# A change to a kernel

A Trainium2 kernel in Tile. Each change is traced through the code before it is run; then its result is given, and at the end why.

## The inputs

From the reference program:

~~~python
D_MODEL = 1024
BATCH = 1
SEQ = 1024
DEPTH = 1
GRID_W = 64
CTX_LEN = 256
N_DIR = 2
S5_WIDTH = 1024
S5_GROUP = 16
S5_GROUPS = S5_WIDTH // S5_GROUP
S5_STATE = 64
S5_DT_MIN = 1e-3
S5_DT_MAX = 1e-1
RWKV_WIDTH = 1024
RWKV_HEAD = 64
RWKV_HEADS = RWKV_WIDTH // RWKV_HEAD
LORA_W = 64
LORA_A = 64
LORA_G = 128
RWKV_COLS = 3 * RWKV_WIDTH + LORA_W + LORA_A + LORA_G
RWKV_SPLITS = (RWKV_WIDTH, 2 * RWKV_WIDTH, 3 * RWKV_WIDTH, 3 * RWKV_WIDTH + LORA_W, 3 * RWKV_WIDTH + LORA_W + LORA_A)
N_IN = S5_WIDTH + RWKV_COLS + 2 * D_MODEL
D_FF = 2816
RMS_EPS = 1e-6
LNX_EPS = 64e-5
kernel_name = "hybrid_s5_rwkv7_convffn_prefix_dit"
_first_inputs = setup_inputs
_narrow_inputs = setup_inputs
~~~

The reference program's inputs, by name, type and shape:

~~~text
x: float32 [1, 1024, 1024]
c: float32 [1, 1024]
ctx: float32 [1, 256, 1024]
c_ctx: float32 [1024]
w_mod: float32 [1, 1024, 6144]
b_mod: float32 [1, 6144]
norm1_g: float32 [1, 1024]
norm2_g: float32 [1, 1024]
w_in: float32 [1, 1024, 6400]
s5_a_re: float32 [1, 2, 64, 64]
s5_a_im: float32 [1, 2, 64, 64]
s5_log_dt: float32 [1, 2, 64]
s5_b_re: float32 [1, 2, 64, 64, 16]
s5_b_im: float32 [1, 2, 64, 64, 16]
s5_c_re: float32 [1, 2, 64, 16, 64]
s5_c_im: float32 [1, 2, 64, 16, 64]
s5_d: float32 [1, 1024]
s5_glu_w: float32 [1, 1024, 2048]
rwkv_mu: float32 [1, 3328]
rwkv_w0: float32 [1, 2, 1024]
rwkv_w_up: float32 [1, 2, 64, 1024]
rwkv_a0: float32 [1, 2, 1024]
rwkv_a_up: float32 [1, 2, 64, 1024]
rwkv_g_up: float32 [1, 128, 1024]
rwkv_k_k: float32 [1, 1024]
rwkv_k_a: float32 [1, 1024]
rwkv_r_k: float32 [1, 2, 16, 64]
rwkv_lnx_g: float32 [1, 1024]
rwkv_lnx_b: float32 [1, 1024]
rwkv_w_out: float32 [1, 1024, 1024]
w_out: float32 [1, 1024, 1024]
ffn_w_up: float32 [1, 1024, 5632]
ffn_conv_w: float32 [1, 3, 5632]
ffn_conv_b: float32 [1, 5632]
ffn_w_down: float32 [1, 2816, 1024]
final_norm_g: float32 [1024]
~~~

## The kernel

This version passes the check below. Parts that the changes do not touch are left out, as marked.

~~~python
import heapq
import math
from contextlib import ExitStack
import numpy as np
import concourse.bass as bass
import concourse.tile as tile
from concourse import mybir
FT = mybir.dt.float32
FR = mybir.dt.float32r
I32 = mybir.dt.int32
AF = mybir.ActivationFunctionType
OP = mybir.AluOpType
# ... lines 13 to 16 left out
CTX = 256
LAT = 1024
T = CTX + LAT
# ... lines 20 to 22 left out
OFF = {}
for _n, _c in (("n1", 8), ("n2", 8), ("fin", 8), ("bmod", 48), ("mu", 26), ("w0", 16), ("a0", 16), ("kk", 8),
               ("ka", 8), ("rk", 16), ("lg", 8), ("lb", 8), ("cw", 132), ("cb", 44), ("c", 8), ("cc", 8)):
    OFF[_n] = _o
    _o += _c
NPAR = _o
class Env:
    pass
def pool(E, st, name, bufs=1, space=None, side=None):
    kw = {"space": space} if space is not None else {}
    if side:
        kw["side"] = side
    if space != MS.DRAM:
        kw["reuse_waits"] = "tile"
    return st.enter_context(E.tc.tile_pool(name=name, bufs=bufs, **kw))
def constants(E):
    nc, p = E.nc, E.const
    E.par_t = p.tile([128, NPAR], FT, name="par_t")
    nc.sync.dma_start(E.par_t, E.I["par"])
    E.par = lambda n, i: E.par_t[:, OFF[n] + i:OFF[n] + i + 1]
    E.ident = p.tile([128, 128], FT, name="ident")
    E.jp = p.tile([128, 128], FT, name="jp")
    nc.gpsimd.iota(E.jp, pattern=[[1, 128]], base=0, channel_multiplier=-1, allow_small_or_imprecise_dtypes=True)
    nc.vector.tensor_scalar(E.ident, E.jp, 0.0, None, op0=OP.is_equal)
    E.ones = p.tile([128, 128], FT, name="ones")
    nc.vector.memset(E.ones, 1.0)
    E.bones = p.tile([128, 128], FT, name="bones")
# ... lines 50 to 52 left out
    E.center = p.tile([128, 128], FT, name="center")
    nc.vector.scalar_tensor_tensor(E.center, E.bones, -1.0 / 64, E.ident, op0=OP.mult, op1=OP.add)
    E.omu = p.tile([128, 26], FT, name="omu")
    nc.vector.tensor_scalar(E.omu, E.par_t[:, OFF["mu"]:OFF["mu"] + 26], -1.0, 1.0, op0=OP.mult, op1=OP.add)
    E.half = p.tile([128, 48], FT, name="half")
    nc.vector.tensor_scalar(E.half[:, 0:32], E.par_t[:, OFF["w0"]:OFF["w0"] + 32], 0.5, None, op0=OP.mult)
    nc.vector.tensor_scalar(E.half[:, 32:48], E.par_t[:, OFF["rk"]:OFF["rk"] + 16], 0.5, None, op0=OP.mult)
    E.ka2 = p.tile([128, 8], FT, name="ka2")
    nc.vector.tensor_scalar(E.ka2, E.par_t[:, OFF["ka"]:OFF["ka"] + 8], -1.0, 2.0, op0=OP.mult, op1=OP.add)
    E.eps = p.tile([128, 5], FT, name="eps")
# ... lines 63 to 66 left out
    E.cond = E.const.tile([128, 8, 2], FT, name="cond")
    nc.scalar.activation(E.cond[:, :, 0], E.par_t[:, OFF["c"]:OFF["c"] + 8], AF.Silu)
    nc.scalar.activation(E.cond[:, :, 1], E.par_t[:, OFF["cc"]:OFF["cc"] + 8], AF.Silu)
    E.mod = E.const.tile([128, 48, 2], FT, name="mod")
def mod_set(E, wp, ps, s, nb=4):
    nc = E.nc
    pm = ps.tile([128, 512], FT, tag=E.dtag, name="pm")
    ms = wp.tile([128, 512], FT, tag="ms", name="ms", bufs=1)
    for q in range(4):
        for kh in (0, 4):
            w = wp.tile([128, 4, 512], FT, tag="wm", name="wm", bufs=nb)
            nc.sync.dma_start(w, E.I["wmod"][4 * s + q, :, kh:kh + 4])
            for k in range(4):
                nc.tensor.matmul(pm[32 * q:32 * q + 2, :], E.cond[:, kh + k, :], w[:, k, :], start=kh + k == 0,
                                 stop=kh + k == 7, tile_position=(0, 32 * q))
        nc.scalar.activation(ms[32 * q:32 * q + 2, :], pm[32 * q:32 * q + 2, :], AF.Copy)
    for q in range(4):
        pt = ps.tile([128, 4, 2], FT, tag=E.dtag, name="pmt")
        for i in range(4):
            nc.tensor.matmul(pt[:, i, :], ms[32 * q:32 * q + 2, 128 * i:128 * i + 128],
                             E.ident[32 * q:32 * q + 2, 32 * q:32 * q + 2], start=True, stop=True,
                             tile_position=(32 * q, 0))
        m0 = 16 * s + 4 * q
        bm = E.par_t[:, OFF["bmod"] + m0:OFF["bmod"] + m0 + 4]
        nc.vector.tensor_add(E.mod[:, m0:m0 + 4, :], pt, bm[:, :, None].to_broadcast([128, 4, 2]))
def inv_rms(E, wp, ps, x, n, out):
    nc = E.nc
    for t0 in range(0, n, 512):
        m = min(512, n - t0)
        pss = ps.tile([128, 512], FT, tag=E.dtag, name="pss")
        for k in range(8):
            sq = wp.tile([128, 512], FT, tag="sq", name="sq")
# ... lines 99 to 101 left out
def rsqrt(E, wp, src, out, scale, eps, lo=None, w=512):
    nc = E.nc
    m = src.shape[-1]
    v = wp.tile([128, w], FT, tag="sq", name="rs_v")[:, :m]
    y = wp.tile([128, w], FT, tag="rs_y", name="rs_y", bufs=1)[:, :m]
    if lo is None:
        nc.vector.tensor_scalar(v, src, scale, eps, op0=OP.mult, op1=OP.add)
    else:
        nc.vector.tensor_scalar(v, src, lo, None, op0=OP.max)
# ... lines 111 to 115 left out
def load_w(E, wp, src, n=1024):
# ... lines 117 to 125 left out
def dense(E, wp, ps, src, rhs, chunks, evac, nk=8):
    nc = E.nc
    hi, lo = load_w(E, wp, src)
    for t0, n in chunks:
# ... lines 130 to 137 left out
def stage_norm(E, hp, spc):
    nc = E.nc
    E.hh = hp.tile([128, 8, T], FR, name="hh")
    E.hl = hp.tile([128, 8, T], FR, name="hl")
    with ExitStack() as st:
        xp = pool(E, st, "xp")
        wp = pool(E, st, "wp0", 2)
        ps = E.ps
# ... lines 146 to 149 left out
        rs = xp.tile([128, T], FT, name="rs")
# ... lines 151 to 157 left out
        for t0, n in CH_ALL:
# ... lines 159 to 161 left out
        for t0, n in CH_ALL:
            c = slice(t0, t0 + n)
            for k in range(8):
                for i, (a, b) in ((1, (0, CTX)), (0, (CTX, T))):
                    a, b = max(a, t0), min(b, t0 + n)
                    if a < b:
                        nc.scalar.activation(x[:, k, a:b], x[:, k, a:b], AF.Identity, scale=g[:, k, i:i + 1],
                                             bias=E.mod[:, k, i:i + 1])
# ... lines 170 to 193 left out
    nc.vector.scalar_tensor_tensor(out, t, 1.0, q.bitcast(FT), op0=OP.add, op1=OP.mult)
def cmul(E, p, ar, ai, br, bi, cr, ci, shape, tag, neg_i=False):
# ... lines 196 to 207 left out
def s5_tables(E, sp, st):
# ... lines 209 to 214 left out
    for d in range(2):
        src = E.I["s5dt"][d:d + 1, :]
# ... lines 217 to 236 left out
    nc.scalar.activation(sh, th, AF.Sin, scale=0.5)
# ... lines 238 to 267 left out
    E.pin = sp.tile([128, 2, 8, G], FT, name="s5_pin")
    E.pout = sp.tile([128, 2, 8, G], FT, name="s5_pout")
# ... lines 270 to 282 left out
    E.s5dd = sp.tile([16, G], FT, name="s5_d")
# ... lines 284 to 296 left out
def s5_pow(E, sp, pw, x, g0, neg_i=False):
    sh = [128, 4, 8, 16]
    pv = [pw[:, r, :, g0:g0 + 4].rearrange("p s g -> p g s")[:, :, :, None].to_broadcast(sh) for r in range(2)]
    xv = [x[:, r][:, :, None, :].to_broadcast(sh) for r in range(2)]
    tr = sp.tile(sh, FT, tag="s5tr", name="s5tr")
# ... lines 302 to 304 left out
def s5_in(E, sp, ps, q):
    nc = E.nc
    S = sp.tile([128, 2, 16, 160], FT, tag="s5S", name="s5S", bufs=2)
    for i4 in range(4):
# ... lines 309 to 312 left out
        tr, ti = s5_pow(E, sp, E.pin, bb, g0)
        bt = sp.tile([128, 4, 2, 128], FT, tag="s5H", name="s5bt", bufs=3)
        for gp in range(2):
            pb = ps.tile([128, 2, 2, 128], FT, tag="ch", name="s5pb")
# ... lines 317 to 330 left out
def s5_scan(E, sp, S, q):
    nc = E.nc
    B = S.rearrange("p r g (k j) -> p r g k j", j=8)
# ... lines 334 to 354 left out
    E.cd = E.dram.tile([16, 128, 3, 512], FT, name="s5cd")
# ... lines 356 to 386 left out
def s5_out(E, sp, ps, S, q):
    nc = E.nc
    for i4 in range(4):
        g0 = 16 * q + 4 * i4
        M = sp.tile([128, 4, 128], FT, tag="s5tt", name="s5M")
# ... lines 392 to 400 left out
        py = ps.tile([128, 4, 128], FT, tag="ch", name="s5py")
# ... lines 402 to 414 left out
        nc.scalar.activation(t, t, AF.Tanh, scale=math.sqrt(2.0 / math.pi))
# ... lines 416 to 420 left out
def shift_lerp(E, m, raw, xs, lat_only):
    nc = E.nc
    def add(pa, pb, out, src):
        nc.vector.scalar_tensor_tensor(out, src, E.par_t[pa:pb, OFF["mu"] + m:OFF["mu"] + m + 1], out,
                                       op0=OP.mult, op1=OP.add)
    cuts = [0, 832, 1664, 2496, 3328]
    for qi in range(4):
        pa, pb = max(cuts[qi] - 128 * m, 0), min(cuts[qi + 1] - 128 * m, 128)
# ... lines 429 to 447 left out
def stage_a(E):
    nc = E.nc
    with ExitStack() as st:
# ... lines 451 to 454 left out
        ps = E.ps
# ... lines 456 to 459 left out
        E.u_load = u_load
# ... lines 461 to 476 left out
        def k_job(j):
# ... lines 478 to 480 left out
            rs = wp.tile([128, 320], FT, tag="kkr", name="kkr", bufs=1)
            for t0, n in [(i, 320) for i in range(0, T, 320)]:
                sq = wp.tile([128, 320], FT, tag="sq", name="sqk")
# ... lines 484 to 492 left out
        S = s5_in(E, sp, ps, 0)
        for q in range(4):
# ... lines 495 to 500 left out
            S = nxt
# ... lines 502 to 507 left out
        for j in range(8):
# ... lines 509 to 512 left out
            for i in range(0, 10, 4):
                pv = ps.tile([128, 4, 128], FT, tag="pz", name="pvt")
# ... lines 515 to 519 left out
            for c in (slice(0, CTX), slice(CTX, T)):
                src, dst = (E.vT_d[j, d, c].rearrange("t (h c) -> h t c", h=2) for d in range(2))
# ... lines 522 to 526 left out
    E.mask = p.tile([128, 64], FT, name="mask")
    for h in range(2):
        o = slice(64 * h, 64 * h + 64)
        nc.vector.tensor_scalar(E.mask[o], E.jp[o, o], 0.0, None, op0=OP.is_ge)
    E.m65 = p.tile([128, 4 * 65], FT, name="m65")
# ... lines 532 to 535 left out
OWN = (slice(0, 64), slice(64, 128))
# ... lines 537 to 546 left out
        self.eng, self.cost, self.emit = eng, cost, emit
        self.deps = [x for x in deps if x is not None]
        self.succ, self.due, self.take, self.give, self.ready = [], 1e9, None, None, 0.0
        self.cols, self.fill, self.tag, self.key = 0.0, None, None, False
LAG = {"p": 0.27, "a": 0.22, "v": 0.22, "g": 0.25, "s": 2.2, None: 0.0}
LX, LS = 0.0, 0.0
class Plan:
# ... lines 554 to 556 left out
    def add(self, eng, cost, deps, emit=None, take=None, give=None):
        n = Node(eng, cost * (PEF if eng == "p" else 1.0), deps, emit)
        n.take, n.give = take, give
        self.nodes.append(n)
        return n
    def order(self):
# ... lines 563 to 572 left out
        first = [n.due for n in nodes]
# ... lines 574 to 589 left out
        wait = {e: [] for e in LAG}
# ... lines 591 to 602 left out
        def arrive(n):
            heapq.heappush(wait[n.eng], (n.ready, seq[id(n)], n))
# ... lines 605 to 619 left out
        while True:
# ... lines 621 to 625 left out
            done = True
            while hot and hot[0][0] < now - 3.4:
                total -= hot.pop(0)[1]
            for e in heaps:
                w, h = wait[e], heaps[e]
# ... lines 631 to 635 left out
                if w:
                    nxt = min(nxt, w[0][0])
                    done = False
                if h or (e == "p" and fills):
                    done = False
# ... lines 641 to 695 left out
        self.plan, self.tile, self.users = plan, tile, []
    def renew(self):
        n = self.plan.add(None, 0.0, self.users)
        self.users = []
        return n
def prep_nodes(E, g, c0, d, k):
    nc, j, pl = E.nc, g.j, E.plan
# ... lines 703 to 707 left out
    t0 = 64 * c0
    if d == 1 and lat:
        t0 = CTX + T - t0 - n
    ts = slice(t0, t0 + n)
    bs = slice(t0 - CTX, t0 - CTX + n)
    o_ = (lambda t: t) if d == 0 else (lambda t: t[:, ::-1])
    blk = g.B[c0]
    lane = E.lanes[k % LANES]
    own = lane.renew()
    gates = [own, blk.gate, g.Lgate[bi], g.PCgate, g.wlload, E.wload]
    kk, kx, r, ta, P, PI, BK = (lane.tile[x] for x in ("kk", "kx", "r", "ta", "P", "PI", "BK"))
    Q, BT, L = blk.Q[:, d], blk.BT[:, d], batch(g.L[bi], bi)[:, d, i0:i0 + 4]
    RB = blk.RB[:, d] if lat else None
    use = []
    def op(eng, cost, deps, emit, **kw):
        x = pl.add(eng, cost, deps, emit, **kw)
        use.append(x)
        x.tag = (g.idx, c0, d)
        return x
    def dma(dst, src):
        return op("s", 0.5, [own], lambda: nc.sync.dma_start(dst, src))
    lkk, lkx = dma(kk, E.kk_d[j, :, ts]), dma(kx, E.k_d[j, :, ts])
    lr = dma(r, E.r_d[j, :, bs]) if lat else None
    ms = op("g", 0.1, [own], lambda: nc.gpsimd.memset(P[:, :, 0:1], 0.0))
    zn = op("p", 0.88, gates, None, take="F")
    zn.cols = 2048
# ... lines 734 to 736 left out
    zn.emit = z
    th = []
    for half in range(2):
        b = 16 * half + 8 * d + j
        def tanh(half=half, b=b):
            src = o_(E.ps(zn)[:, n * half:n * half + n])
            nc.scalar.activation(ta if half else P[:, :, 1:65], src if half else v3(src), AF.Tanh,
                                 bias=E.half[:, b:b + 1], scale=0.5)
        th.append(op("a", 0.36, [zn, ms], tanh, give=zn))
# ... lines 746 to 749 left out
    epi = op("a", 0.4, [scan], lambda: nc.scalar.activation(PI, P[:, :, 1:65], AF.Exp, scale=KAP,
                                                             bias=E.eps[:, 2:3]))
    ep = op("a", 0.31, [epi], lambda: nc.scalar.activation(P, P, AF.Exp, scale=-KAP))
    pc = op("g", 0.1, [ep], lambda: nc.gpsimd.tensor_copy(g.PC.tile[:, d, c0:c0 + nb], P[:, :, 64]))
    q = [op("v", 0.34, [ep, lkk], lambda o=OWN[e], e=e: nc.vector.scalar_tensor_tensor(
        Q[o, e, :, 0:64], v3(o_(kk))[o], -1.0, P[o, :, 0:64], op0=OP.mult, op1=OP.mult)) for e in range(2)]
    t1 = op("v", 0.34, [th[1]] + q, lambda: nc.vector.scalar_tensor_tensor(kk, o_(ta), 1.0, kk, op0=OP.add,
                                                                           op1=OP.mult))
    tid = op("g", 0.54, [t1], lambda: nc.gpsimd.tensor_scalar(ta, ta, E.par("ka", j), E.ka2[:, j:j + 1], op0=OP.mult,
                                                              op1=OP.add))
    tk = op("v", 0.34, [tid, lkx], lambda: nc.vector.tensor_mul(ta, ta, o_(kx)))
    bk = [op("v", 0.34, [t1, epi], lambda o=OWN[e], e=e: nc.vector.tensor_mul(
        BK[o, :, 128 * e:128 * e + 64], v3(o_(kk))[o], PI[o])) for e in range(2)]
    bkk = op("v", 0.34, [tk, epi], lambda: nc.vector.tensor_mul(BK[:, :, 64:128], v3(ta), PI))
    rq = []
    if lat:
        rq = [op("v", 0.34, [ep, lr], lambda o=OWN[e], e=e: nc.vector.tensor_mul(
            Q[o, e, :, 64:128], v3(o_(r))[o], P[o, :, 1:65])) for e in range(2)]
# ... lines 768 to 774 stand in the diff
        nc.gpsimd.affine_select(x, x, pattern=[[0, 4]] + [[1, 2]] * lat + [[1, 64]], compare_op=OP.is_gt, fill=0.0, base=0,
                                channel_multiplier=-1)
    mq, mrb = [], []
    for e in range(2):
        o, x = OWN[e], OWN[1 - e]
        sc = []
        for h in range(2):
            deps = [bk[e], bkk, q[e]] + (rq[e:e + 1] if lat else []) + sc
            w = op("p", (0.42 if lat else 0.22), deps, None, take=None if h else "F")
            sc.append(w)
            def mm(h=h, e=e, o=o, first=sc[0]):
                pt = E.ps(first).rearrange("p (q t) -> p q t", t=128)
                for i in (2 * h, 2 * h + 1):
                    nc.tensor.matmul(pt[:, i, 0:nn], BK[o, i, 64 * e:64 * e + 128], Q[o, e, i, 0:nn], start=True,
                                     stop=True)
            w.emit, w.cols = mm, 4 * nn
        pt = lambda f=sc[0]: E.ps(f).rearrange("p (q t) -> p q t", t=128)
        lev = op("a", 0.27, [sc[1]], lambda o=o, pt=pt: nc.scalar.activation(L[o], pt()[o, :, 0:64], AF.Copy),
                 give=sc[0])
        g.Lnodes[bi].append(lev)
        lev.key = True
        g.L[bi].users.append(lev)
        dst = Q[x, e, :, 0:nn]
        cp = op("a", 0.48 if lat else 0.27, [sc[1]], lambda x=x, dst=dst, pt=pt: nc.scalar.activation(
            dst, pt()[x, :, 0:nn], AF.Copy), give=sc[0])
        mq.append(op("g", 0.64 if lat else 0.38, [cp], lambda dst=dst: mask(dst)))
        if lat:
            mrb.append(op("v", 0.34, [sc[1]], lambda o=o, pt=pt: nc.vector.tensor_mul(
                RB[o], pt()[o, :, 64:128], E.mask[o, None, :].to_broadcast([64, 4, 64])), give=sc[0]))
    bt = []
    for e in range(2):
        pb = op("p", 0.22, [bk[e], bkk, blk.gate], None, take="F")
        def tr(pb=pb, e=e, o=OWN[e]):
            pt = E.ps(pb)[:, 0:256].rearrange("p (i t) -> p i t", t=64)
            for i in range(nb):
                nc.tensor.transpose(pt[:, i], BK[o, i, 64 * e:64 * e + 128], E.ident[o, o])
        pb.emit = tr
        bt.append(op("a", 0.27, [pb], lambda pb=pb, e=e: nc.scalar.activation(
            BT[:, :, e, :], E.ps(pb)[:, 0:256].rearrange("p (i t) -> p i t", t=64), AF.Copy), give=pb))
    lane.users += use
    g.wlusers += use[:12]
    g.PC.users.append(pc)
    blk.users += q + rq + mq + mrb + bt
    blk.x[d] = q + rq + mq
    blk.y[d], blk.bt[d], blk.pc[d] = mrb, bt, pc
def inverse_nodes(E, g, bi):
    nc, pl = E.nc, E.plan
    nb = BATCHES[bi][1]
    m = 2 * nb
    L, S, M = g.L[bi], E.inv, E.mrg
# ... lines 825 to 833 left out
    sq = lambda t, o, m0, m1, c0, c1: t[o].rearrange("l (m w) -> l m w", w=16)[:, m0:m1, c0:c1]
    gate, mgate, txg = S.renew(), M.renew(), g.TXgate[bi]
    use = []
    def op(eng, cost, deps, emit, **kw):
        x = pl.add(eng, cost, deps, emit, **kw)
        use.append(x)
        x.cols = 40
        return x
    st = [op("s", 0.5, g.Lnodes[bi], lambda h=h, s=s, ln=ln: nc.sync.dma_start(
        LD[ln].rearrange("c s t -> s c t"), Lf[s:s + 32, 0:m, 32 * h:32 * h + 32])) for h, s, ln in grp]
    last = [op("s", 0.5, st + [gate], lambda o=o, b=b: nc.sync.dma_start(
        sq(LN, o, 0, 16, 0, 16), LD[0:4 * m, b, b])) for o, b in half]
    al = slice(0, 64 + 4 * m)
    for s in range(14, -1, -1):
        lo, hi = s + 1, 16
        k = hi - lo
        last = [op("v", 0.07 + k * k / 960.0, last, lambda lo=lo, hi=hi, k=k, s=s: nc.vector.tensor_tensor(
            out=PR[al, :k * k].rearrange("l (c m) -> l c m", c=k), in0=sq(TN, al, lo, hi, lo, hi).rearrange("l m c -> l c m"),
            in1=LN[al, None, 16 * s + lo:16 * s + hi].to_broadcast([64 + 4 * m, k, k]), op=OP.mult))]
        last = [op("v", 0.07 + k * k / 960.0, last, lambda lo=lo, hi=hi, k=k, s=s: nc.vector.tensor_reduce(
# ... lines 854 to 859 left out
    use = []
    at = [op("s", 0.5, sa + [mgate], lambda s=s, ln=ln: nc.sync.dma_start(AT[s:s + 32, 0:m], AD[ln].rearrange("c s t -> s c t")))
          for h, s, ln in grp]
    tb = [op("s", 0.5, sn + [mgate], lambda s=s, ln=ln: nc.sync.dma_start(
        TB[s:s + 16, 0:m], TD[ln, 16:32, :].rearrange("c s t -> s c t"))) for h, s, ln in grp]
    tx = [op("s", 0.5, sn + [txg], lambda h=h, s=s, ln=ln: nc.sync.dma_start(
        Tf[s:s + 32, 0:m, 32 * h:32 * h + 32], TD[ln].rearrange("c s t -> s c t"))) for h, s, ln in grp]
    def merge(deps, cost, width, mm, cut=8, n=m, c00=0):
# ... lines 868 to 877 left out
    def mm1(pz, i, c):
        for h, s, ln in grp:
            r = slice(s, s + 16)
            nc.tensor.matmul(pz[r, i, :], Lf[r, c, 32 * h + 16:32 * h + 32], AT[r, c, 0:16], start=True, stop=True,
                             tile_position=(s, s))
# ... lines 883 to 886 left out
    def mm3(pz, i, c):
        for h, s, ln in grp[0:2]:
            r = slice(s, s + 16)
            nc.tensor.matmul(pz[s:s + 32, i, :], TB[r, c, :], ZT[r, c, 0:16], start=True, stop=True,
                             tile_position=(s, s))
    cost16 = 0.06 + m / 75.0
    f, w, pz = merge(at, 0.08, 16, mm1)
    z1 = [op("a", cost16, [w], lambda s=s, pz=pz: nc.scalar.activation(ZT[s:s + 16, 0:m, 0:16], pz()[s:s + 16], AF.Copy),
             give=f) for h, s, ln in grp]
# ... lines 896 to 901 left out
    g.tx[bi] = [None, None]
# ... lines 903 to 916 left out
        g.tx[bi][d] = [op("a", 0.32, [w], lambda s=s, pz=pz, cs=cs: nc.scalar.activation(
            Tf[s:s + 32, cs, 32:64], pz()[s:s + 32], AF.Copy), give=f) for s in (0, 64)]
# ... lines 919 to 921 left out
def chain_nodes(E, g):
    nc, pl, j = E.nc, E.plan, g.j
    ED = [(e, d) for d in range(2) for e in range(2)]
    at = lambda i: (g.B[i // 4 * 4], i % 4)
    due = lambda i: (20 * g.idx + i + 1) * PERIOD / 20
    def values(c0):
        B, t0 = g.B[c0], 64 * c0
        sl, gate = E.SV.next()
        B.SV, B.SVgate, B.SVslot = sl.tile, gate, sl
        for d in range(2):
            for e in range(2):
                src = E.vT_d[j, d, t0:t0 + 256, 64 * e:64 * e + 64].rearrange("(i t) c -> t i c", t=64)
# ... lines 934 to 937 left out
    zero = pl.add("v", 0.3, [g.B[0].SVgate], lambda SV=g.B[0].SV: [nc.vector.memset(SV[OWN[e], :, e, 0, :], 0.0)
# ... lines 939 to 941 left out
    def step(i):
        lat, end = i >= 4, i == NCH - 1
        bi = BATCH(i)
        B, s = at(i)
        TX, si = g.TX[bi], i - BATCHES[bi][0]
        Q, SV, BT = B.Q, B.SV, B.BT
        RB = B.RB if lat else None
        use = []
        def op(eng, cost, deps, emit, **kw):
            x = pl.add(eng, cost, deps, emit, **kw)
            use.append(x)
            return x
        ex, sp, nx, eu = [], [], [None, None], []
        for d in range(2):
            sl = E.X[d][(20 * g.idx + i) % 2]
            X = sl.tile
# ... lines 958 to 966 left out
        y1 = None
        if lat:
            y1 = op("p", 0.26, state[0] + state[1] + B.x[0] + B.x[1], None, take="Y")
            def m1(n=y1):
# ... lines 971 to 975 left out
            y1.emit, y1.cols = m1, 512
        if not end:
            for d in range(2):
                sl = E.SP[d][(20 * g.idx + i) % 2]
                w = sl.renew()
                sp.append([op("a", 0.24, state[d] + [B.pc[d], w], lambda d=d, e=e, sl=sl: nc.scalar.activation(
                    sl.tile[OWN[e]], SV[OWN[e], d, e, s, :], AF.Copy, scale=g.PC.tile[OWN[e], d, i:i + 1]))
                    for e in range(2)])
                sl.users += sp[d]
        for d in range(2):
            X = E.X[d][(20 * g.idx + i) % 2]
            u = op("p", 0.14, [ex[d]] + g.tx[bi][d], None)
# ... lines 988 to 991 left out
            u.emit, u.cols = mu, 128
            X.users.append(u)
            TX.users.append(u)
            r = []
            for e in range(2):
                if d == 0:
                    r.append(op("v", 0.135, [u, nx[d], y1] + (sp[d] if sp else []), lambda d=d, e=e, u=u: nc.vector.tensor_copy(
                        SV[OWN[e], d, e, s, :], E.ps(u)[OWN[e], 0:64])))
                else:
                    r.append(op("a", 0.105, [u, nx[d], y1] + (sp[d] if sp else []), lambda d=d, e=e, u=u: nc.scalar.activation(
                        SV[OWN[e], d, e, s, :], E.ps(u)[OWN[e], 0:64], AF.Copy)))
            eu.append(r + (sp[d] if sp else []))
            E.tail[d] = r
        if not end:
# ... lines 1006 to 1008 left out
            for d in range(2):
                u = op("p", 0.14, eu[d] + B.bt[d], None)
                u.bank = 4 + d
                def ms(n=u, d=d):
# ... lines 1013 to 1015 left out
                u.emit, u.cols = ms, 256
                sl = E.SP[d][(20 * g.idx + i) % 2]
                state[d] = [op("v", 0.2, [u, BN.SVgate] + sp[d], lambda d=d, e=e, u=u, SP=sl.tile:
# ... lines 1019 to 1023 left out
                sl.users += state[d]
                BN.SVslot.users += state[d]
                g.PC.users += state[d] + sp[d]
        if lat:
            y2 = op("p", 0.26, eu[0] + eu[1] + B.y[0] + B.y[1], None)
            def m2(n=y1):
                pY = E.ps(n)[:, 0:128].rearrange("p (d t) -> p d t", d=2)
                for e, d in ED:
                    nc.tensor.matmul(pY[OWN[e], d], SV[OWN[e], d, e, s, :], RB[OWN[e], d, s, :], start=False,
                                     stop=d == 1, skip_group_check=True)
            y2.emit, y2.cols = m2, 256
            ey = op("a", 0.16, [y2], lambda n=y1: nc.scalar.activation(
                RB[:, :, s, :], E.ps(n)[:, 0:128].rearrange("p (d t) -> p d t", d=2), AF.Copy), give=y1)
            ey.due = due(i) + 2
# ... lines 1038 to 1088 stand in the diff
        self.slots, self.i = [Slot(plan, t) for t in tiles], 0
    def next(self):
        self.i += 1
        s = self.slots[(self.i - 1) % len(self.slots)]
        return s, s.renew()
def filler_nodes(E, p):
    nc, pl = E.nc, E.plan
    tiles = lambda n, k, sh, dt: [p.tile(sh, dt, tag=f"{n}{i}", name=f"{n}{i}") for i in range(k)]
    xh, xl = (p.tile([128, 8, 512], FR, tag=n, name=n) for n in ("fxh", "fxl"))
    raws = Ring(pl, tiles("fr", NRAW, [128, 512], FT))
    ws = Ring(pl, list(zip(tiles("fwh", NW, [128, 512], FR), tiles("fwl", NW, [128, 512], FR))))
    outs = Ring(pl, tiles("fo", NOUT, [128, 512], FT))
    state = [None, None, None, None]
    xs = Slot(pl, None)
    def add(eng, cost, deps, emit, **kw):
        n = pl.add(eng, cost, deps, emit, **kw)
        n.fill = FDUE
        return n
    def split(src, hi, lo, deps, scale=1.0):
        raw, gate = raws.next()
        ld = add("s", 0.5, [gate], lambda: nc.sync.dma_start(raw.tile, src))
        h = add("a", 0.48, [ld] + deps, lambda: nc.scalar.activation(hi, raw.tile, AF.Copy, scale=scale))
        l = add("v", 0.55, [h], lambda: nc.vector.scalar_tensor_tensor(lo, raw.tile, scale, hi, op0=OP.mult, op1=OP.subtract))
        raw.users = [h, l]
        return [h, l]
    def dense(src, have, evac):
        first = None
        for half in range(2):
            w, gate = ws.next()
            hi, lo = w.tile
            parts = split(src[:, 512 * half:512 * half + 512], hi, lo, [gate])
            for q in range(0, 4, FGRP):
                k = 4 * half + q
                n = add("p", 0.64 * FGRP, sum((have[k + i] for i in range(FGRP)), parts), None, take=None if first else "D")
                first = first or n
                def mm(k=k, hi=hi, lo=lo, first=first, q=q):
                    o = E.ps(first)
                    for i in range(FGRP):
                        c = slice(128 * (q + i), 128 * (q + i) + 128)
                        nc.tensor.matmul(o, hi[:, c], xh[:, k + i], start=k + i == 0, stop=False)
                        nc.tensor.matmul(o, hi[:, c], xl[:, k + i], start=False, stop=False)
                        nc.tensor.matmul(o, lo[:, c], xh[:, k + i], start=False, stop=k + i == 7)
                n.emit, n.cols = mm, 1536 * FGRP
                w.users.append(n)
                xs.users.append(n)
                if state[2]:
                    n.deps.append(state[2])
                state[2] = n
        evac(first, n)
    def gate(i, t0):
        def evac(first, last):
            o, g = outs.next()
            src = lambda: E.ps(first)
            if i < 8:
                dst, mem = o.tile.rearrange("p (s n) -> p n s", s=8), o.tile.rearrange("p (s n) -> p s n", s=8)
                src = lambda: E.ps(first).rearrange("p (n s) -> p n s", s=8)
                out = E.sg_d[i].rearrange("p (s n) -> p s n", s=8)[:, :, t0 // 8:t0 // 8 + 64]
            else:
                dst = mem = o.tile
                out = E.sg_d[i, :, t0:t0 + 512]
            n = add("a", 0.48, [last, g], lambda: nc.scalar.activation(dst, src(), AF.Tanh, scale=0.5), give=first)
            o.users = [add("g", 1.0, [n], lambda: nc.gpsimd.dma_start(out, mem))]
        return evac
    def glu(i, t0):
        m, c = i // 2, slice(t0, t0 + 512)
        def evac_b(first, last):
            sb, g = outs.next()
            n = add("a", 0.48, [last, g], lambda: nc.scalar.activation(sb.tile, E.ps(first), AF.Tanh), give=first)
            state[3] = sb, n
        def evac_a(first, last):
            sb, n = state[3]
            sg, g = outs.next()
            ld = add("s", 0.5, [g, written[m]], lambda: nc.sync.dma_start(sg.tile, E.sg_d[m, :, c]))
            x = add("v", 0.65, [last, n], lambda: nc.vector.scalar_tensor_tensor(
                sb.tile, sb.tile, 1.0, E.ps(first), op0=OP.add, op1=OP.mult), give=first)
            y = add("v", 0.6, [x, ld], lambda: nc.vector.scalar_tensor_tensor(
                sb.tile, sg.tile, 1.0, sb.tile, op0=OP.add, op1=OP.mult))
            o = add("g", 1.0, [y], lambda: nc.gpsimd.dma_start(E.acc_d[m, :, c], sb.tile))
            sg.users, sb.users = [ld, y], [n, x, y, o]
        return evac_a if i % 2 else evac_b
    written = {}
    for phase in range(4):
        t0 = 512 * (phase % 2)
        g = xs.renew()
        src = E.ge_d if phase >= 2 else E.xn_d
        have = [split(src[q, :, t0:t0 + 512], xh[:, q], xl[:, q], [g], 0.25 if phase >= 2 else 1.0) for q in range(8)]
        for i in range(16):
            if phase < 2:
                dense(E.I["win"][34 + i], have, gate(i, t0))
                written[i] = pl.nodes[-1]
            else:
                dense(E.I["glu"][i // 2 + 8 * (1 - i % 2)], have, glu(i, t0))
def stage_b(E, js=range(8)):
    nc = E.nc
    with ExitStack() as st:
        E.plan = pl = Plan({"F": (0, 1, 2, 3), "Y": (6,), "D": (7,)})
        tile_ = lambda p, sh, n: p.tile(sh, FT, tag=n, name=n)
        E.pc = pool(E, st, "pc")
        rwkv_consts(E)
        p = pool(E, st, "pinv")
        E.inv = Slot(pl, {n: tile_(p, [128, 256], n) for n in ("LN", "TN", "TT")})
        E.inv.tile["PR"] = tile_(p, [128, 225], "PR")
        E.mrg = Slot(pl, {n: tile_(p, [128, 16, 32], n) for n in ("AT", "ZT", "TB")})
        nc.gpsimd.memset(E.inv.tile["TN"], 0.0)
        nc.gpsimd.memset(E.inv.tile["TN"][:, 0:256:17], 1.0)
        E.tail = [[], []]
        E.nbatch = 0
        TXs = Ring(pl, [tile_(p, [128, 16, 64], f"TX{k}") for k in range(2)])
        for x in TXs.slots:
            nc.gpsimd.memset(x.tile, 0.0)
        Ls = Ring(pl, [tile_(p, [128, 16, 64], f"L{k}") for k in range(2)])
        E.X = [[Slot(pl, tile_(p, [128, 64], f"X{d}{k}")) for k in range(2)] for d in range(2)]
        E.SP = [[Slot(pl, tile_(p, [128, 64], f"SP{d}{k}")) for k in range(2)] for d in range(2)]
        PCs = [Slot(pl, tile_(p, [128, 2, NCH], f"PC{k}")) for k in range(3)]
        wls = Ring(pl, [tile_(p, [128, 2, 2, 128], f"wl{k}") for k in range(2)])
        for x in wls.slots:
            nc.gpsimd.memset(x.tile, 0.0)
        E.lanes = []
        for k in range(LANES):
            q = pool(E, st, f"lane{k}")
            t = {n: tile_(q, [128, 256], f"{n}{k}") for n in ("kk", "kx", "r", "ta")}
            t.update(P=tile_(q, [128, 4, 65], f"P{k}"), PI=tile_(q, [128, 4, 64], f"PI{k}"),
                     BK=tile_(q, [128, 4, 192], f"BK{k}"))
            E.lanes.append(Slot(pl, t))
        E.SV = Ring(pl, [tile_(p, [128, 2, 2, 4, 64], f"SV{k}") for k in range(2)])
        ring = []
        for k in range(NBLK):
            q = pool(E, st, f"blk{k}")
            b = Group()
            b.Q = tile_(q, [128, 2, 2, 4, 128], f"Q{k}")
            b.BT = tile_(q, [128, 2, 4, 2, 64], f"BT{k}")
            b.RB = tile_(q, [128, 2, 4, 64], f"RB{k}")
            b.users = []
            ring.append(b)
        nl = k = 0
# ... lines 1224 to 1232 stand in the diff
                for half, n in enumerate(("w_up", "a_up")):
                    nc.sync.dma_start(wl.tile[64 * half:64 * half + 64, :, half], E.I[n].rearrange("d l c -> l d c")[
                        :, :, j * 128:(j + 1) * 128])
            g.wlload = pl.add("s", 1.0, [gate], load)
            g.wlusers = wl.users
            g.PC = PCs[idx % 3]
            g.PCgate = g.PC.renew()
            g.TX, g.TXgate, g.L, g.Lgate, g.Lnodes = [], [], [], [], []
            return g
        def blk_of(g, c0):
            nonlocal nl
            t = ring[nl % NBLK]
            nl += 1
            b = Group()
            b.Q, b.BT, b.RB = t.Q, t.BT, t.RB
            b.gate = pl.add(None, 0.0, t.users)
            b.users = t.users = []
            b.x, b.y, b.bt, b.pc, b.out = [None] * 2, [None] * 2, [None] * 2, [None] * 2, []
            g.B[c0] = b
        for idx, j in enumerate(js):
            g = pair(idx, j)
            for bi, (i0, n) in enumerate(BATCHES):
                L, gate = Ls.next()
                g.L.append(L)
                g.Lgate.append(gate)
                g.Lnodes.append([])
                for c0 in range(i0 + n - 4, i0 - 1, -4) if bi == 0 else range(i0, i0 + n, 4):
                    blk_of(g, c0)
                    for d in range(2):
                        prep_nodes(E, g, c0, d, k)
                        k += 1
                for x, y in zip((g.TX, g.TXgate), TXs.next()):
                    x.append(y)
                inverse_nodes(E, g, bi)
                if bi == 0:
                    step, done = chain_nodes(E, g), 0
# ... lines 1269 to 1274 stand in the diff
        ET = mybir.EngineType
        with E.tc.manual_schedule(engines={ET.PE, ET.Activation, ET.DVE}):
            for n in todo:
                if n.emit is not None:
                    n.emit()
def split_in(E, hi, lo, x):
    E.nc.scalar.activation(hi, x, AF.Copy)
    E.nc.vector.tensor_sub(lo, x, hi)
def stage_c(E):
    nc = E.nc
    CHS = ((0, 512), (512, 512))
    st = ExitStack()
    wp = pool(E, st, "wpC", 2)
    ps = E.ps
    s_r, s_m = ExitStack(), ExitStack()
    def operand(name, side="right", st=s_r):
        gp = pool(E, st, name, side=side)
        hi = gp.tile([128, 8, LAT], FR, name=name + "h")
# ... lines 1293 to 1304 stand in the diff
        nc.sync.dma_start(t, E.yg_d[i])
        split_in(E, yh[:, i, :], yl[:, i, :], t)
    gt = E.const.tile([128, 8], FT, name="gt")
    nc.vector.tensor_scalar(gt, E.mod[:, 16:24, 0], 0.5, None, op0=OP.mult)
    for m in range(8):
        sg = wp.tile([128, LAT], FT, tag="ld", name="sgb")
        nc.sync.dma_start(sg, E.sg_d[8 + m])
        av = gp.tile([128, 8, 128], FT, tag="av", name="av", bufs=2)
        nc.sync.dma_start(av.rearrange("p s n -> p (s n)"), E.acc_d[m])
        def evac(pt, t0, n):
            tmp = gp.tile([128, 512], FT, tag="tmp", name="mt", bufs=2)
            nc.vector.scalar_tensor_tensor(tmp, sg[:, t0:t0 + n], 1.0, pt, op0=OP.add, op1=OP.mult)
# ... lines 1317 to 1319 left out
        dense(E, wp, ps, E.I["rwo"][m], rhs, CHS, evac)
    s_r.close()
    s_hx = ExitStack()
    hx = pool(E, s_hx, "hxp", side="right").tile([128, 8, LAT], FT, name="hx")
    for m in range(8):
        xt = wp.tile([128, LAT], FT, tag="ld", name="xt")
        nc.sync.dma_start(xt, E.I["xT"][128 * m:128 * m + 128, :])
# ... lines 1327 to 1329 left out
        dense(E, wp, ps, E.I["wo"][m], rhs_m, CHS, evac)
# ... lines 1331 to 1335 left out
    nc.vector.scalar_tensor_tensor(g2, E.mod[:, 32:40, 0], 1.0, E.par_t[:, OFF["n2"]:OFF["n2"] + 8],
                                   op0=OP.add, op1=OP.mult)
    rs = gp.tile([128, LAT], FT, name="rs2")
    with ExitStack() as s_n:
        inv_rms(E, pool(E, s_n, "nrm", side="left"), ps, lambda k, t0, m: hx[:, k, t0:t0 + m], LAT, rs)
    for k in range(8):
        t = wp.tile([128, LAT], FT, tag="ld", name="h2t")
        nc.vector.tensor_mul(t, hx[:, k, :], rs)
        nc.vector.tensor_scalar(t, t, g2[:, k:k + 1], E.mod[:, 24 + k, 0:1], op0=OP.mult, op1=OP.add)
        split_in(E, h2[:, k, :], h2l[:, k, :], t)
    s_hx.close()
    s_p = ExitStack()
    p = pool(E, s_p, "ffp", side="right").tile([128, 22, LAT], FT, name="p")
    def conv(m, out):
# ... lines 1350 to 1352 left out
        def evac(pt, t0, n):
            nc.scalar.activation(z[:, 1 + t0:1 + t0 + n], pt, AF.Copy)
            nc.scalar.activation(out[:, t0:t0 + n], pt, AF.Identity, scale=E.par("cw", 44 + m), bias=E.par("cb", m))
        dense(E, wp, ps, E.I["up"][m], rhs, CHS, evac)
        nc.vector.scalar_tensor_tensor(out, z[:, 0:LAT], E.par("cw", m), out, op0=OP.mult, op1=OP.add)
        nc.vector.scalar_tensor_tensor(out, z[:, 2:LAT + 2], E.par("cw", 88 + m), out, op0=OP.mult, op1=OP.add)
    for m in range(22):
        zg = wp.tile([128, LAT], FT, tag="ld", name="zg")
# ... lines 1361 to 1371 left out
    with ExitStack() as st2:
        pd = pool(E, st2, "psd", 1, MS.PSUM)
        for t0, n in CHS:
            o = [pd.tile([128, 512], FT, tag=f"o{m}", name=f"o{m}") for m in range(8)]
            for k in range(22):
                ph = dp.tile([128, 512], FR, tag="ph", name="ph")
                pl = dp.tile([128, 512], FR, tag="pl", name="pl")
# ... lines 1379 to 1389 left out
    rs = dp.tile([128, LAT], FT, tag="rs3", name="rs3", bufs=1)
    inv_rms(E, dp, E.ps, lambda k, t0, m: hx[:, k, t0:t0 + m], LAT, rs)
    for m in range(8):
        o = wp.tile([128, LAT], FT, tag="ld", name="o")
        nc.vector.scalar_tensor_tensor(o, hx[:, m, :], E.par("fin", m), rs, op0=OP.mult, op1=OP.mult)
# ... lines 1395 to 1404 left out
    def tile(self, shape, dt, tag=None, name=None):
        return self.p.tile(shape, dt, tag=tag, name=name, bufs=self.nb[tag])
def body(tc, I, O, stages="abc", dumps=()):
    E = Env()
    E.tc, E.nc, E.I, E.O = tc, tc.nc, I, O
# ... lines 1410 to 1416 left out
    E.dump = dump
    def ps_alloc(nb=None):
        E.ps = PsumPool(E, nb or {"d": 4})
    def ps_free():
        E.ps.st.close()
    E.ps_alloc, E.ps_free = ps_alloc, ps_free
    E.nraw = 1
    with ExitStack() as st:
        E.const = pool(E, st, "const")
        E.dram = pool(E, st, "dram", 1, MS.DRAM)
        dt = lambda n, s: E.dram.tile(s, FT, name=n, tag=n)
        E.u_d = dt("u_d", [8, 128, 8, 160])
        E.ge_d = dt("ge_d", [8, 128, LAT])
        E.r_d = dt("r_d", [8, 128, LAT])
        E.k_d = dt("k_d", [8, 128, T])
        E.kk_d = dt("kk_d", [8, 128, T])
        E.v_d = dt("v_d", [8, 128, T])
        E.sg_d = dt("sg_d", [16, 128, LAT])
        E.yg_d = dt("yg_d", [8, 128, LAT])
        E.y_d = dt("y_d", [8, 2, 128, LAT])
        E.gd_d = dt("gd_d", [128, LAT])
        E.bon_d = dt("bon_d", [8, 2, 128, LAT])
        E.wda_d = dt("wda_d", [128, T])
        E.xn_d = dt("xn_d", [8, 128, LAT])
        E.vT_d = dt("vT_d", [8, 2, T, 128])
        E.inv_d = [[dt(f"{n}{k}", [64, 32, 32]) for n in ("LD", "TD", "AD")] for k in range(3)]
        E.acc_d = dt("acc_d", [8, 128, LAT])
        E.hx_d = dt("hx_d", [8, 128, LAT])
        constants(E)
        with ExitStack() as st0:
            zero = pool(E, st0, "zero").tile([64, 256], FT, name="zero")
# ... lines 1448 to 1477 left out
    tiles = lambda w: np.ascontiguousarray(
        w.reshape(8, 128, w.shape[1] // 128, 128).transpose(2, 1, 0, 3).reshape(w.shape[1] // 128, 128, 1024))
# ... lines 1480 to 1518 left out
~~~

## The check

Each version is built for the chip and then run in the instruction-level simulator with its race detector on. The run must end, and the outputs must be finite and agree with the reference within bounds. A version can fail by a data race, a semaphore race, a deadlock, NaN or inf, wrong values, a read of memory that it has not written, or a refusal by the build. The simulator fills memory that was never written with NaN and refuses most reads of bytes that still belong to an earlier tile. Tile gives a tile its slot at its first write; tiles of one tag take their slots in the order in which the code first writes them, while other ready work may be reordered; a deadlock over slots is found when the kernel is built.

## Change 1, to the kernel above

~~~diff
--- before.py
+++ after.py
@@ -768,7 +768,7 @@
         rkh = E.half[:, 32 + 8 * d + j:33 + 8 * d + j]
         bon = op("v", 0.4, [tk] + rq, lambda: nc.vector.scalar_tensor_tensor(r, o_(ta), rkh, r, op0=OP.mult,
                                                                               op1=OP.mult))
-        op("g", 1.0, [bon], lambda: nc.gpsimd.dma_start(E.bon_d[j, d, :, bs], r))
+        g.done.append(op("g", 1.0, [bon], lambda: nc.gpsimd.dma_start(E.bon_d[j, d, :, bs], r)))
     def mask(x):
         if lat:
             x = x.rearrange("p c (f t) -> p c f t", t=64)
@@ -1038,51 +1038,100 @@
             B.out.append(ey)
             if s == 3:
                 for d in range(2):
-                    op("g", 1.0, B.out, lambda d=d: nc.gpsimd.dma_start(
-                        E.y_d[j, d, :, 64 * (i - 7):64 * (i - 3)], RB[:, d].rearrange("p c t -> p (c t)")))
+                    g.done.append(op("g", 1.0, B.out, lambda d=d: nc.gpsimd.dma_start(
+                        E.y_d[j, d, :, 64 * (i - 7):64 * (i - 3)], RB[:, d].rearrange("p c t -> p (c t)"))))
         B.users += use
         B.SVslot.users += use
     return step
-def group_final(E, fp, j, ptag="d"):
-    nc, ps = E.nc, E.ps
-    gw = fp.tile([128, 128], FT, tag="gw", name="gw")
-    nc.sync.dma_start(gw, E.I["g_up"][:, j * 128:(j + 1) * 128])
+def final_nodes(E, g):
+    nc, pl, j = E.nc, E.plan, g.j
+    done = pl.add(None, 2.0, g.done)
     for t0 in (0, 512):
+        sl, gate = E.fin.next()
+        Y, y1, b0, b1, vb, gd = (sl.tile[:, i] for i in range(6))
+        gw = E.gw[id(sl)]
         c = slice(t0, t0 + 512)
-        tl = {}
-        for n, src in (("y0", E.y_d[j, 0, :, c]), ("y1", E.y_d[j, 1, :, 512 - t0:1024 - t0]),
-                       ("b0", E.bon_d[j, 0, :, c]), ("b1", E.bon_d[j, 1, :, c]), ("v", E.v_d[j, :, CTX + t0:CTX + t0 + 512]), ("gd", E.gd_d[:, c])):
-            tl[n] = fp.tile([128, 512], FT, tag=n, name="f" + n)
-            nc.sync.dma_start(tl[n], src)
-        Y, sq, vb = tl["y0"], tl["y1"], tl["v"]
-        nc.vector.tensor_add(Y, Y, tl["y1"][:, ::-1])
-        pm = ps.tile([128, 512], FT, tag=ptag, name="pcen")
-        nc.tensor.matmul(pm, E.center, Y, start=True, stop=True)
-        nc.scalar.activation(Y, pm, AF.Copy)
-        nc.scalar.activation(sq, Y, AF.Square)
-        pv = ps.tile([128, 512], FT, tag=ptag, name="pvar")
-        nc.tensor.matmul(pv, E.bones, sq, start=True, stop=True)
-        rs = fp.tile([128, 512], FT, tag="rs", name="frs")
-        nc.scalar.activation(rs, pv, AF.Abs_reciprocal_sqrt, scale=1.0 / 64, bias=E.eps[:, 3:4])
-        nc.scalar.activation(sq, rs, AF.Square)
-        nc.vector.scalar_tensor_tensor(sq, pv, 64 * 64e-5, sq, op0=OP.add, op1=OP.mult)
-        nc.scalar.activation(sq, sq, AF.Identity, scale=-0.5 / 64, bias=E.eps[:, 4:5])
-        nc.vector.tensor_mul(Y, Y, rs)
-        nc.vector.tensor_mul(Y, Y, sq)
-        nc.vector.tensor_add(tl["b0"], tl["b0"], tl["b1"])
-        pb = ps.tile([128, 512], FT, tag=ptag, name="pbon")
-        nc.tensor.matmul(pb, E.bones, tl["b0"], start=True, stop=True)
-        nc.vector.tensor_mul(vb, vb, pb)
-        nc.vector.scalar_tensor_tensor(Y, Y, E.par("lg", j), vb, op0=OP.mult, op1=OP.add)
-        pg = ps.tile([128, 512], FT, tag=ptag, name="pgate")
-        nc.tensor.matmul(pg, gw, tl["gd"], start=True, stop=True)
-        nc.vector.scalar_tensor_tensor(Y, Y, E.par("lb", j), pg, op0=OP.add, op1=OP.mult)
-        nc.gpsimd.dma_start(E.yg_d[j, :, c], Y)
+        use = []
+        def op(eng, cost, deps, emit, **kw):
+            n = pl.add(eng, cost, deps, emit, **kw)
+            n.fill = FDUE
+            use.append(n)
+            return n
+        def load(dst, src):
+            return op("s", 0.5, [gate, done], lambda: nc.sync.dma_start(dst, src))
+        def mm(w, x, deps):
+            n = op("p", 0.88, deps, None, take="F")
+            n.emit, n.cols = lambda: nc.tensor.matmul(E.ps(n), w, x, start=True, stop=True), 2048
+            return n
+        ly = [load(Y, E.y_d[j, 0, :, c]), load(y1, E.y_d[j, 1, :, 512 - t0:1024 - t0])]
+        lb = [load(b0, E.bon_d[j, 0, :, c]), load(b1, E.bon_d[j, 1, :, c])]
+        lv, lg = load(vb, E.v_d[j, :, CTX + t0:CTX + t0 + 512]), load(gd, E.gd_d[:, c])
+        lw = load(gw, E.I["g_up"][:, j * 128:(j + 1) * 128])
+        a = op("v", 0.6, ly, lambda Y=Y, y1=y1: nc.vector.tensor_add(Y, Y, y1[:, ::-1]))
+        pc = mm(E.center, Y, [a])
+        a = op("a", 0.48, [pc], lambda Y=Y, pc=pc: nc.scalar.activation(Y, E.ps(pc), AF.Copy), give=pc)
+        a = op("a", 0.48, [a], lambda Y=Y, y1=y1: nc.scalar.activation(y1, Y, AF.Square))
+        pv = mm(E.bones, y1, [a])
+        b = op("v", 0.6, lb, lambda b0=b0, b1=b1: nc.vector.tensor_add(b0, b0, b1))
+        pb = mm(E.bones, b0, [b])
+        vb_ = op("v", 0.6, [pb, lv], lambda vb=vb, pb=pb: nc.vector.tensor_mul(vb, vb, E.ps(pb)), give=pb)
+        rs = b1
+        def inv(pv=pv, rs=rs, y1=y1):
+            nc.scalar.activation(rs, E.ps(pv), AF.Abs_reciprocal_sqrt, scale=1.0 / 64, bias=E.eps[:, 3:4])
+            nc.scalar.activation(y1, rs, AF.Square)
+        a = op("a", 3.5, [pv, b], inv, give=pv)
+        m = op("v", 0.6, [a], lambda pv=pv, y1=y1: nc.vector.scalar_tensor_tensor(
+            y1, E.ps(pv), 64 * 64e-5, y1, op0=OP.add, op1=OP.mult), give=pv)
+        n_ = op("a", 0.48, [m], lambda y1=y1: nc.scalar.activation(y1, y1, AF.Identity, scale=-0.5 / 64, bias=E.eps[:, 4:5]))
+        m = op("v", 0.6, [a], lambda Y=Y, rs=rs: nc.vector.tensor_mul(Y, Y, rs))
+        m = op("v", 0.6, [m, n_], lambda Y=Y, y1=y1: nc.vector.tensor_mul(Y, Y, y1))
+        m = op("v", 0.6, [m, vb_], lambda Y=Y, vb=vb: nc.vector.scalar_tensor_tensor(
+            Y, Y, E.par("lg", j), vb, op0=OP.mult, op1=OP.add))
+        pg = mm(gw, gd, [lg, lw])
+        m = op("v", 0.6, [m, pg], lambda Y=Y, pg=pg: nc.vector.scalar_tensor_tensor(
+            Y, Y, E.par("lb", j), E.ps(pg), op0=OP.add, op1=OP.mult), give=pg)
+        op("g", 1.0, [m], lambda Y=Y, c=c: nc.gpsimd.dma_start(E.yg_d[j, :, c], Y))
+        sl.users += use
+def mod_nodes(E, s):
+    nc, pl = E.nc, E.plan
+    first = last = None
+    q4 = range(4)
+    for k in range(8):
+        sl, gate = E.fin.next()
+        ld = pl.add("s", 0.5, [gate], lambda sl=sl, k=k: nc.sync.dma_start(
+            sl.tile[:, 0:4], E.I["wmod"][4 * s:4 * s + 4, :, k, :].rearrange("q p c -> p q c")))
+        wait = pl.add(None, 2.0, [ld])
+        n = pl.add("p", 0.95, [wait, last], None, take=None if first else "F")
+        first = first or n
+        def mm(k=k, sl=sl):
+            for q in q4:
+                nc.tensor.matmul(E.ps(first)[32 * q:32 * q + 2], E.cond[:, k, :], sl.tile[:, q], start=k == 0, stop=k == 7,
+                                 tile_position=(0, 32 * q))
+        n.emit, n.cols, n.fill = mm, 128, FDUE
+        sl.users = [ld, n]
+        last = n
+    sl, gate = E.fin.next()
+    ms = sl.tile[:, 0]
+    zero = pl.add("g", 0.5, [gate], lambda: nc.gpsimd.memset(ms, 0.0))
+    cp = [pl.add("a", 0.48, [last, zero], lambda q=q: nc.scalar.activation(
+        ms[32 * q:32 * q + 2], E.ps(first)[32 * q:32 * q + 2], AF.Copy), give=first) for q in q4]
+    n = pl.add("p", 0.4, cp, None, take="F")
+    def tr():
+        for i in range(4):
+            nc.tensor.matmul(E.ps(n)[:, 8 * i:8 * i + 8], ms[:, 128 * i:128 * i + 128],
+                             E.ident.rearrange("p (q t) -> p q t", t=32)[:, :, 0:2], start=True, stop=True)
+    n.emit, n.fill = tr, FDUE
+    m0 = 16 * s
+    bm = E.par_t[:, OFF["bmod"] + m0:OFF["bmod"] + m0 + 16].rearrange("p (q i) -> p q i", i=4)
+    pl.add("v", 0.15, [n], lambda: nc.vector.tensor_add(
+        E.mod[:, m0:m0 + 16, :].rearrange("p (q i) t -> p q i t", i=4),
+        E.ps(n)[:, 0:32].rearrange("p (i q t) -> p q i t", i=4, t=2), bm[:, :, :, None].to_broadcast([128, 4, 4, 2])), give=n)
+    sl.users = [zero, n] + cp
 LANES, PERIOD, SLACK, EVAC, STRETCH = 2, 120.0, 3.0, 5.0, 3.0
 FORCE, WARM = 4200.0, 5000.0
 TICK, HOT, COLD = 3.413, 3060.0, 1.75
 PEF = 1.0
-NBLK, NRAW, NW, NOUT = 6, 2, 2, 4
+NBLK, NRAW, NW, NOUT, NFIN = 5, 2, 2, 4, 1
 FDUE, FGRP = 8.0, 1
 class Ring:
     def __init__(self, plan, tiles):
@@ -1224,9 +1273,13 @@
         E.wda = tile_(p, [128, T], "wda")
         E.wload = pl.add("s", 0.5, [], lambda: nc.sync.dma_start(E.wda, E.wda_d))
         E.ps = lambda n: E.banks[n.bank]
+        E.fin = Ring(pl, [tile_(p, [128, 6, 512], f"fin{k}") for k in range(NFIN)])
+        E.gw = {id(x): tile_(p, [128, 128], f"gw{k}") for k, x in enumerate(E.fin.slots)}
+        for s in (1, 2):
+            mod_nodes(E, s)
         def pair(idx, j):
             g = Group()
-            g.idx, g.j, g.B, g.tx = idx, j, {}, [None] * 3
+            g.idx, g.j, g.B, g.tx, g.done = idx, j, {}, [None] * 3, []
             wl, gate = wls.next()
             g.wl = wl.tile
             def load():
@@ -1269,6 +1322,7 @@
                 for done in range(done, i0 + n - (bi < 2)):
                     step(done)
                 done += 1
+            final_nodes(E, g)
         filler_nodes(E, p)
         todo = pl.order()
         E.span = pl.span
@@ -1293,12 +1347,6 @@
         lo = gp.tile([128, 8, LAT], FR, name=name + "l")
         return gp, hi, lo, lambda k, t0, n: (hi[:, k, t0:t0 + n], lo[:, k, t0:t0 + n])
     gp, yh, yl, rhs = operand("yg")
-    with ExitStack() as s_f:
-        fp = pool(E, s_f, "fp", 2)
-        for m in range(8):
-            group_final(E, fp, m)
-            if m in (0, 4):
-                mod_set(E, fp, ps, 1 + m // 4, 2)
     _, mh, ml, rhs_m = operand("mx", "left", s_m)
     for i in range(8):
         t = wp.tile([128, LAT], FT, tag="ld", name="ygt")
~~~

### Trace

1. The hunks in order.
- 768: the `bon_d` store joins `g.done`.
- 1038a: the `y_d` stores join `g.done`.
- 1038b: `group_final` becomes `final_nodes`. It uses six 512-column slices of `E.fin`, `E.gw`, and "F" banks 0 to 3 through take/give.
- 1038c: the new `mod_nodes` loads `wmod` into `fin[:, 0:4]`, accumulates in one F bank, then writes `E.mod[:, 16s:16s+16]`.
- 1038d: `NBLK` goes from 6 to 5; `NFIN` is 1.
- 1224: tiles `fin0` [128, 6, 512] and `gw0` [128, 128]; `mod_nodes` for s = 1, 2; `g.done`.
- 1269: `final_nodes(E, g)` after each pair.
- 1293: pool `fp`, `group_final` and two `mod_set` calls leave stage C.

2. SBUF space. `fin0` is 6·512·4 = 12288 B per partition and `gw0` is 512 B, together 12800 B. One block holds Q 8192 B, BT 4096 B and RB 2048 B, together 14336 B. Stage B shrinks by 1536 B, so space does not refuse.

3. Ring of five blocks: does a block gate cover all its users? A pair has 20 chunks, hence five blocks. With `NBLK` 5, the first block of pair 1 (nl = 5) takes slot 0, and `b.gate` collects `t.users` at that moment. All steps of pair 0 are built before `pair(1, ...)`, and `B.users += use` extends the same list in place. The gate therefore includes the chain ops and the `y_d` stores that read RB.

4. Who writes the DRAM bytes before `final_nodes` reads them? The `y_d` stores at i = 7, 11, 15, 19 cover columns 0:256, 256:512, 512:768 and 768:1024. Every load depends on `done`, which depends on all of `g.done`, so the stores are emitted first and Tile tracks the pool tiles `y_d` and `bon_d`. `v_d` and `gd_d` were already read under these names; their writers are among the lines left out.

5. Late-binding closures. `load` binds `dst` and `src` as parameters, `mm` binds `n`, `w` and `x`, and the lambdas bind `Y`, `y1`, `c` by default. `j` is fixed per call. In `mod_nodes`, the inner `mm` binds `sl=sl` and `first` never changes after k = 0. `tr` and the final add use `n`, whose last assignment is the transposing node. No closure sees a later value.

6. Reuse inside `fin`. `rs = b1` is overwritten by `inv`, which depends on `b`, the reader of `b1`. `y1` is overwritten by Square after the add, through the chain add, `pc`, Copy. `inv` overwrites `y1` after `pv` has read it. The arithmetic matches the removed code term by term. With one slot, `renew` for t0 = 512 waits on all of `use`, including the `yg_d` store and `pg`, the reader of `gw`.

7. PSUM readers of `pv`. ScalarE reads it in `inv` and VectorE in the next op, which depends on `inv`. The Trainium skill, page "PSUM — Partial Sum Buffer", states that two engines on one bank and quadrant collide, reads included. Here the VectorE op reads `y1`, which `inv` writes last, so a data dependency separates them. Two `give=pv` follow the pattern of `give=sc[0]`; the counting in `order` is left out.

8. Bank exhaustion in the plan. `final_nodes` can hold `pc`, `pv`, `pb` and `pg`. `pg` depends only on `lg` and `lw`, so it may take a bank early. `pb` frees after `lv`. `pc` frees at once, and `pv` needs only `b`. With `pg` holding one bank, three remain, and prep nodes release theirs without waiting on `final_nodes`. The mod accumulation holds `first` over eight loads, each gated only on the previous matmul node. No cycle closes.

9. The mod accumulation across nodes. At k = 0, four matmuls with `start=True` write partitions 0:2, 32:34, 64:66 and 96:98 of one bank, 512 columns each. The same skill page states that groups in different quadrants of one bank are independent, so the four starts do not clear each other. These are column tiles of one row tile, with K = 128, which may share a bank. At k = 1 to 7 the sums add. The bank stays taken until the four `cp` give it. The four groups are now open together, where `mod_set` ran them in turn. Whether a group check objects to that is not printed; `m2` passes `skip_group_check=True` for groups that share quadrants by column, which is a different case.

10. The new load. `wmod[4s:4s+4, :, k, :]` is [4, 128, 512], rearranged on the DRAM side to p q c. It matches `fin[:, 0:4]` with contiguous rows of 2 KiB. The index k agrees with the old `kh + k`.

11. `ms` and the transposing matmul. `memset` zeroes all 128 partitions of `fin[:, 0]`, and `cp` then writes the pairs of rows. The contraction over 128 partitions meets only written bytes. The moving operand is `ident` viewed [128, 4, 2], columns 32q + t, eight in all. Output column 8i + 2q + t equals `ms[32q + t, 128i + p]`. The four groups share quadrants, but each is a single start-and-stop matmul on disjoint columns, so clearing bits leaves the data intact.

12. The final add. The view "(i q t) -> q i t" gives index 16s + 4q + i, equal to the old `m0 + i` with `m0 = 16s + 4q`. It has one PSUM input and three free dims, and `bm` broadcasts over t. For s = 2 it writes 32:48, inside the 48 rows.

13. The slot after the mod tail. `sl.users = [zero, n] + cp` covers every access to `ms`. The final add touches only PSUM, `par_t` and `E.mod`. For s = 2, k = 0, the load into `fin[:, 0:4]` waits for `n`.

14. The removed block. `E.mod[:, 16:48]` is read in stage C (`gt`, `g2`, `24 + k`), and `yg_d` is read there too. Both are now written earlier in program order, and the removed code carried no manual waits. `stage_norm` shows only k below 8.

15. Neighbours on the engines. The reversed add has both inputs at partition 0. ScalarE gains table switches between `Abs_reciprocal_sqrt` and Exp or Tanh, which costs time. GpSimd touches only SBUF and DRAM. Nodes marked `fill` now take "F" and include engines a, v, g and s, as the filler's own nodes do. Nodes of `mod_nodes` without a fill keep `due` 1e9 until `order` revises it, in lines left out.

16. Weighing. No printed line gives a certain fault. The riskiest new access is the reuse of the single `fin0` slot and the F bank held across eight nodes. `sl.users = [ld, n]`, `sl.users += use` and the four `give=first` close them. The remaining risk lies in the unprinted `order` and in a group check on the interleaved accumulations. The version is expected to pass.

Verdict before the run: it passes the check (chance of passing: 66 in 100).

### Result

The version passed the check.

## Why change 1 passed

A near version failed with a data race:

~~~text
PsumBankConflict: PSUM bank conflict (core 0): PE WRITE(bank3_7638) and the earlier PE WRITE(bank3_7638) both use PSUM bank 6, partitions 0-31, and nothing orders them: the earlier instruction is PE instruction #3326 and engine PE is only synchronized with PE instructions through #3316. PSUM collision: two Tensor Engine matmuls from different row tiles (stationary operands at SBUF partitions 0 and 32, tiling mode 32x128) write the same PSUM bank quadrant (partitions 0-127 and 0-127) without ordering. The PE array runs different row tiles of one tiling mode concurrently; on trn2 this is NRT error 1004 (PSUM_COLLISION) at 4 or more fp32 columns per matmul and silently wrong sums at 1-2 columns [cut]
~~~

From that version to this one:

~~~diff
--- before.py
+++ after.py
@@ -1113,20 +1113,19 @@
     sl, gate = E.fin.next()
     ms = sl.tile[:, 0]
-    cp = [pl.add("a", 0.48, [last, gate], lambda q=q: nc.scalar.activation(
+    zero = pl.add("g", 0.5, [gate], lambda: nc.gpsimd.memset(ms, 0.0))
+    cp = [pl.add("a", 0.48, [last, zero], lambda q=q: nc.scalar.activation(
         ms[32 * q:32 * q + 2], E.ps(first)[32 * q:32 * q + 2], AF.Copy), give=first) for q in q4]
-    n = pl.add("p", 1.2, cp, None, take="F")
+    n = pl.add("p", 0.4, cp, None, take="F")
     def tr():
-        for q in q4:
-            for i in range(4):
-                nc.tensor.matmul(E.ps(n)[:, 8 * q + 2 * i:8 * q + 2 * i + 2], ms[32 * q:32 * q + 2, 128 * i:128 * i + 128],
-                                 E.ident[32 * q:32 * q + 2, 32 * q:32 * q + 2], start=True, stop=True,
-                                 tile_position=(32 * q, 0))
+        for i in range(4):
+            nc.tensor.matmul(E.ps(n)[:, 8 * i:8 * i + 8], ms[:, 128 * i:128 * i + 128],
+                             E.ident.rearrange("p (q t) -> p q t", t=32)[:, :, 0:2], start=True, stop=True)
     n.emit, n.fill = tr, FDUE
     m0 = 16 * s
-    bm = E.par_t[:, OFF["bmod"] + m0:OFF["bmod"] + m0 + 16]
-    a = pl.add("v", 0.15, [n], lambda: nc.vector.tensor_add(
-        E.mod[:, m0:m0 + 16, :], E.ps(n)[:, 0:32].rearrange("p (m t) -> p m t", t=2), bm[:, :, None].to_broadcast([128, 16, 2])),
-        give=n)
-    sl.users = cp + [n]
+    bm = E.par_t[:, OFF["bmod"] + m0:OFF["bmod"] + m0 + 16].rearrange("p (q i) -> p q i", i=4)
+    pl.add("v", 0.15, [n], lambda: nc.vector.tensor_add(
+        E.mod[:, m0:m0 + 16, :].rearrange("p (q i) t -> p q i t", i=4),
+        E.ps(n)[:, 0:32].rearrange("p (i q t) -> p q i t", i=4, t=2), bm[:, :, :, None].to_broadcast([128, 4, 4, 2])), give=n)
+    sl.users = [zero, n] + cp
 LANES, PERIOD, SLACK, EVAC, STRETCH = 2, 120.0, 3.0, 5.0, 3.0
 FORCE, WARM = 4200.0, 5000.0
~~~

The weakest place was `tr` in `mod_nodes`, which writes all its results into one bank, `E.ps(n)`.

The deciding rule comes from the Trainium skill, page "PSUM — Partial Sum Buffer": different row tiles of one tiling mode may not write one bank × quadrant together, and software must order them; different column tiles may share a bank.

The near version issued 16 matmuls over four row tiles, with `ms[32 * q:32 * q + 2, ...]` and `tile_position=(32 * q, 0)`, all into `E.ps(n)`. Its message names two PE writes with stationary operands at partitions 0 and 32, tiling mode 32x128, output partitions 0-127. That fits q = 0 against q = 1 in `tr`, and the repair, which changes only these lines of `mod_nodes`, passes. It agrees with the skill page on error 1004. It names bank 6 of `bank3_7638`, while "F" lists 0 to 3; the mapping in `E.banks` is left out.

The passing kernel's `mod_set` has the same row-tiled matmuls, protected by a fresh `pt = ps.tile(...)` for each q.

This version contracts over all 128 partitions: four matmuls on `ms[:, 128 * i:128 * i + 128]`, with no row tile. That reads 120 partitions that `cp` does not write. `nc.gpsimd.memset(ms, 0.0)` clears them first, ordered by `[last, zero]`. Behaviour on the chip: not run.

The trace in hindsight. Step 11 decided it, showing a 128-partition contraction over zeroed bytes, though it never tested `tr` against the row-tile rule; step 9 applied that rule only to the accumulation.

Step 8 is true in "`pb` frees after `lv`": the bank is given at `vb_`, which waits on `pb` and `lv`. "`pv` needs only `b`" holds too, though two nodes give the bank: `inv`, which waits on `b`, and the first `m`, which waits only on `inv`. What is false there is "holds `first` over eight loads": the bank is taken at the first matmul, after that matmul's own load, so it is held over the seven later loads.

Steps 3, 4, 7, 14 and 15 rested on left-out lines; step 7 also leaned on the pattern of `give=sc[0]`.

The pass settles, for the simulator, the group check on four open accumulations and the handling of give and `due` in `order`.

To carry over. When matmuls that each had their own PSUM tile are gathered into one bank, list the start partition of each stationary operand, because different row tiles of one tiling mode must not write the same bank × quadrant unordered. If the contraction is widened to 128 partitions instead, check that every added partition is written first.
